# A change to a kernel

A Trainium2 kernel in raw Bass. Each change is traced through the code before it is run; then its result is given, and at the end why.

## The inputs

From the reference program:

~~~python
D_MODEL = 1024
BATCH = 1
SEQ = 1024
DEPTH = 2
ROPE_THETA = 10000.0
NORM_EPS = 1e-6
Q_BLOCK = 128
DIFF_HEADS = 4
DIFF_HEAD_DIM = 64
DIFF_QK_WIDTH = DIFF_HEADS * 2 * DIFF_HEAD_DIM
DIFF_WIDTH = DIFF_HEADS * 2 * DIFF_HEAD_DIM
DIFF_SUBLN_EPS = 1e-5
MLA_HEADS = 4
MLA_NOPE_DIM = 64
MLA_ROPE_DIM = 32
MLA_V_DIM = 64
MLA_Q_RANK = 256
MLA_KV_RANK = 128
MLA_WIDTH = MLA_HEADS * MLA_V_DIM
RET_HEADS = 4
RET_QK_DIM = 64
RET_V_DIM = 64
RET_CHUNK = 128
RET_QK_WIDTH = RET_HEADS * RET_QK_DIM
RET_WIDTH = RET_HEADS * RET_V_DIM
RET_GN_EPS = 1e-6
MIX_WIDTH = DIFF_WIDTH + MLA_WIDTH + RET_WIDTH
IN_SIZES = (DIFF_QK_WIDTH, DIFF_QK_WIDTH, DIFF_WIDTH,
            MLA_Q_RANK, MLA_KV_RANK, MLA_ROPE_DIM,
            RET_QK_WIDTH, RET_QK_WIDTH, RET_WIDTH, RET_WIDTH)
IN_COLS = sum(IN_SIZES)
FFN_HIDDEN = -(-8 * D_MODEL // (3 * 256)) * 256
kernel_name = "hybrid_diff_mla_retention_block"
_drawn_inputs = setup_inputs
def setup_inputs(seed: int = 0) -> dict:
    key = jax.random.key(seed)
    ks = jax.random.split(key, 24)
    f32 = jnp.float32
    L = DEPTH
    def dense(k, shape, fan_in):
        return jax.random.normal(k, shape, f32) * (fan_in ** -0.5)
    def gain(k, shape):
        return 1.0 + 0.01 * jax.random.normal(k, shape, f32)
    x = jax.random.normal(ks[0], (BATCH, SEQ, D_MODEL), f32)
    positions = (jnp.arange(SEQ, dtype=jnp.int32)[None, :]
                 + jax.random.randint(ks[1], (BATCH, 1), 0, 1024, dtype=jnp.int32))
    return {
        "x": x,
        "positions": positions,
        "attn_norm": gain(ks[2], (L, D_MODEL)),
        "w_in": dense(ks[3], (L, D_MODEL, IN_COLS), D_MODEL),
        "diff_lam_q1": 0.1 * jax.random.normal(ks[4], (L, DIFF_HEAD_DIM), f32),
        "diff_lam_k1": 0.1 * jax.random.normal(ks[5], (L, DIFF_HEAD_DIM), f32),
        "diff_lam_q2": 0.1 * jax.random.normal(ks[6], (L, DIFF_HEAD_DIM), f32),
        "diff_lam_k2": 0.1 * jax.random.normal(ks[7], (L, DIFF_HEAD_DIM), f32),
        "diff_subln": gain(ks[8], (L, 2 * DIFF_HEAD_DIM)),
        "mla_q_norm": gain(ks[9], (L, MLA_Q_RANK)),
        "mla_w_uq": dense(ks[10], (L, MLA_Q_RANK, MLA_HEADS * (MLA_NOPE_DIM + MLA_ROPE_DIM)), MLA_Q_RANK),
        "mla_kv_norm": gain(ks[11], (L, MLA_KV_RANK)),
        "mla_w_ukv": dense(ks[12], (L, MLA_KV_RANK, MLA_HEADS * (MLA_NOPE_DIM + MLA_V_DIM)), MLA_KV_RANK),
        "ret_gn_w": gain(ks[13], (L, RET_WIDTH)),
        "ret_gn_b": 0.01 * jax.random.normal(ks[14], (L, RET_WIDTH), f32),
        "w_out": dense(ks[15], (L, MIX_WIDTH, D_MODEL), MIX_WIDTH),
        "ffn_norm": gain(ks[16], (L, D_MODEL)),
        "w_gate": dense(ks[17], (L, D_MODEL, FFN_HIDDEN), D_MODEL),
        "w_up": dense(ks[18], (L, D_MODEL, FFN_HIDDEN), D_MODEL),
        "w_down": dense(ks[19], (L, FFN_HIDDEN, D_MODEL), FFN_HIDDEN),
        "final_norm": gain(ks[20], (D_MODEL,)),
    }
def setup_inputs(seed=0):
    import zlib
    import numpy as np
    out = dict(_drawn_inputs(seed))
    spreads = {}
    factors = {'attn_norm': 3.706,
     'diff_subln': 7.842,
     'mla_q_norm': 8.0,
     'mla_kv_norm': 8.0,
     'ret_gn_w': 8.0,
     'ret_gn_b': 8.0,
     'ffn_norm': 6.233,
     'final_norm': 5.914}
    for name, (base, spread) in spreads.items():
        noise = np.random.default_rng([zlib.crc32(name.encode()), seed]).standard_normal(out[name].shape)
        drawn = base * np.exp(spread * noise) if base else spread * noise
        out[name] = jnp.asarray(drawn.astype(out[name].dtype))
    for name, factor in factors.items():
        out[name] = (out[name] * factor).astype(out[name].dtype)
    return out
~~~

## The kernel

This version passes the check below. Parts that the changes do not touch are left out, as marked.

~~~python
import math
from contextlib import ExitStack
import numpy as np
import concourse.bass as bass
from concourse import mybir
F32 = mybir.dt.float32
F32R = mybir.dt.float32r
I32 = mybir.dt.int32
ALU = mybir.AluOpType
ACT = mybir.ActivationFunctionType
AX_X = mybir.AxisListType.X
P = 128
DEPTH = 2
SEQ = 1024
D = 1024
T = SEQ // P
KD = D // P
DESC = range(T - 1, -1, -1)
DIFF_HEADS, DIFF_DIM = 4, 64
MLA_HEADS, NOPE, ROPE, MLA_V = 4, 64, 32, 64
# ... lines 21 to 23 left out
RET_PAIRS = RET_HEADS // 2
# ... lines 25 to 27 left out
KH = KD // 2
# ... lines 29 to 41 left out
Z_MLA, Z_RET, Z_UNITS = 4 * T, 5 * T, 7 * T
ROPE_RET = 4 * T
# ... lines 44 to 46 left out
PT_RINGS = sum(groups_of_four(t) for t in range(T))
RING = 2 * KD + 4 * (T + PT_RINGS) + (T + 4 * (T + PT_RINGS)) + 2 * T + 2 * 2 * KD
PARTS = 4
# ... lines 50 to 53 left out
def diff_rings():
    ring, after = 2 * KD, {}
# ... lines 56 to 62 left out
PER = dict(
# ... lines 64 to 74 left out
    r_vlo=2 * T, r_take=2 * T, r_xz=2 * T, r_kzhi=2 * T, r_kzlo=2 * T, ri_done=2 * T, r_at=2 * T, r_athi=2 * T, r_atlo=2 * T,
# ... lines 76 to 123 left out
def hybrid_block_kernel(nc, x, positions, attn_norm, w_in, diff_lam_q1, diff_lam_k1, diff_lam_q2, diff_lam_k2,
# ... lines 125 to 133 left out
    KB = 1024
    HT, WSLOT, XREG, EREG, MREG, CREG = 0, 64 * KB, 128 * KB, 160 * KB, 176 * KB, 200 * KB
    def sb(name, shape, dt, at):
        return nc.alloc_sbuf_tensor_at(name, shape, dt, offset=base + at)
# ... lines 138 to 143 left out
    slots = [WSLOT, WSLOT + 32 * KB]
# ... lines 145 to 168 left out
    mpt_hi = [pt_hi, sb("mpt_hi1", [P, T, P], F32R, slots[1])]
    mpt_lo = [pt_lo, sb("mpt_lo1", [P, T, P], F32R, slots[1] + 4 * KB)]
    rope_a = [sb(f"rope_a{i}", [P, 4, 2, 32], F32, MREG + (8 + i) * KB) for i in range(2)]
    rope_b = [sb(f"rope_b{i}", [P, 4, 2, 32], F32, MREG + (10 + i) * KB) for i in range(2)]
    qk_rot = [sb(f"qk_rot{i}", [P, 4, 2, 64], F32, MREG + (12 + 2 * i) * KB) for i in range(2)]
    d_mx = [sb(f"d_mx{i}", [P, P], F32, MREG + 16 * KB + 512 * i) for i in range(2)]
    d_sum = [sb(f"d_sum{i}", [P, P], F32, MREG + 22 * KB + 512 * i) for i in range(2)]
    m_sum = [sb(f"m_sum{i}", [P, MLA_V], F32, slots[1] + 8 * KB + 256 * i) for i in range(2)]
    square_out = sb("square_out", [P, P], F32, MREG + 17 * KB)
    m_q = sb("m_q", [P, T, MLA_HEADS, MLA_QK], F32, MREG)
    m_k = sb("m_k", [P, T, MLA_HEADS, MLA_QK], F32, MREG + 12 * KB)
    m_z = [sb(f"m_z{u}", [P, MLA_COLS], F32, slots[1] + 16 * KB + 4 * MLA_COLS * u) for u in range(T)]
# ... lines 181 to 189 left out
    gn_w = sb("gn_w", [P, RET_W], F32, EREG + 2 * KB)
    gn_b = sb("gn_b", [P, RET_W], F32, EREG + 3 * KB)
    rt_hi = [sb(f"rt_hi{i}", [P, 3, P], F32R, HT + 12 * KB + 1536 * i) for i in range(3)]
    rt_lo = [sb(f"rt_lo{i}", [P, 3, P], F32R, HT + 17 * KB + 1536 * i) for i in range(3)]
    rk_hi = [sb(f"rk_hi{i}", [P, P], F32R, EREG + 10 * KB + 512 * i) for i in range(2)]
# ... lines 195 to 206 stand in the diff
    r_sum = [sb(f"r_sum{i}", [P, 2, RET_DIM], F32, MREG + 13 * KB + 512 + 512 * i) for i in range(2)]
    r_st2 = [sb(f"r_st2{i}", [P, 2, P], F32R, HT + (27 + i) * KB) for i in range(3)]
    r_gate = [sb(f"r_gate{i}", [P, P], F32, MREG + 17 * KB + 512 * i) for i in range(6)]
    r_norm = [sb(f"r_norm{i}", [P, P], F32, MREG + 20 * KB + 512 * i) for i in range(2)]
    r_mx = [sb(f"r_mx{i}", [P, P], F32, MREG + 21 * KB + 512 * i) for i in range(2)]
    rows, rows1 = sb("rows", [P, 4, D], F32, MREG), sb("rows1", [P, 4, D], F32, EREG)
    row_square = sb("row_square", [P, D], F32, MREG + 16 * KB)
# ... lines 214 to 216 left out
    ht_hi_raw = sb("ht_hi_raw", [P, KD, SEQ], F32, HT)
    ht_lo_raw = sb("ht_lo_raw", [P, KD, SEQ], F32, HT + 32 * KB)
    h_t2, h_t3, h_t4 = (h_part(f"h_t{i}", HT + (96 + 16 * (i - 2)) * KB) for i in (2, 3, 4))
    first, second = slice(0, 512), slice(512, SEQ)
    low, high = slice(0, KH), slice(KH, KD)
# ... lines 222 to 227 left out
    f12 = sb("f12", [P, KH, 512], F32, MREG)
    u1, u2, u3, a0, a1 = ([sb(f"{n}_{m}", [P, 512], F32, (MREG + 8 * KB, EREG + 12 * KB)[m] + 2 * i * KB) for m in range(2)]
                          for i, n in enumerate(("u_one", "u_two", "u_three", "act_zero", "act_one")))
    as2, as3, as4 = (sb(f"act_s{i}", [P, 512], F32, MREG + (18 + 2 * (i - 2)) * KB) for i in (2, 3, 4))
# ... lines 232 to 258 left out
    ident = keep("ident", [P, P])
# ... lines 260 to 276 left out
    xz = small(2, 4)
# ... lines 278 to 311 left out
    with ctx:
        ctx.enter_context(nc.allow_non_contiguous_dma(reason="columns of gains and positions, a few KB"))
        banks = ctx.enter_context(nc.psum_tensor("banks", [P, 8, 512], F32))
        S = {name: ctx.enter_context(nc.semaphore(name)) for name in PER}
# ... lines 316 to 323 left out
        NORM_BANKS = (4, 5, 6, 7)
        RET_INNER, RET_STATE, RET_OUT = (0, 1), 7, (2, 3)
        def tokens(t, n=1):
            return slice(t * P, (t + n) * P)
# ... lines 328 to 331 left out
        MLA_UNITS = MLA_HEADS * T
        MLA_STEPS = range(MLA_UNITS + 3)
        RET_UNITS = RET_PAIRS * T
        ret_unit_at = {(7 if n < T else 13) + n: n for n in range(RET_UNITS)}
# ... lines 336 to 342 left out
        def _(sp):
            sp.dma_start(consts[:], const_dram).then_inc(S["const_in"], 16)
            sp.dma_start(ident[:], const_dram[:, C_IDENT:C_IDENT + P]).then_inc(S["const_in"], 16)
            sp.dma_start(xz[:], const_dram[:, C_XZ:C_XZ + 8]).then_inc(S["const_in"], 16)
# ... lines 347 to 353 left out
            with sp.Fori(0, DEPTH) as L:
# ... lines 355 to 406 left out
                for h in range(MLA_HEADS):
                    for t in DESC:
                        a = DIFF_HEADS * T + h * T + (T - 1 - t)
                        store_mixed("o_out", a + 1, t, MIX_MLA + h * MLA_V, MLA_V, m_mx[a % 2][:], a)
                        if h * T + T - 1 - t == 9:
                            sp.wait_ge(S["z_done"], L * PER["z_done"] + Z_RET + T)
                            load_ret(1)
                        if h * T + T - 1 - t == 25:
                            sp.wait_ge(S["z_done"], L * PER["z_done"] + Z_UNITS)
                            load_out(0)
                sp.wait_ge(S["pv_done"], L * PER["pv_done"] + ATT_UNITS)
                arrives(decay[:], decay_dram.rearrange("p (a n) -> p a n", a=RET_PAIRS), "ret_in")
                arrives(gn_w[:], ret_gn_w[L].partition_broadcast(P), "ret_in")
                arrives(gn_b[:], ret_gn_b[L].partition_broadcast(P), "ret_in")
# ... lines 421 to 431 stand in the diff
                            f"x_back{half}")
                wgv = w_gate[L].rearrange("(k p) n -> p k n", p=P)
                wuv = w_up[L].rearrange("(k p) n -> p k n", p=P)
                wdv = w_down[L].rearrange("(h k p) (c n) -> h c p k n", h=2, p=P, c=2)
                def load_gu(m, g, name):
# ... lines 437 to 450 left out
                sp.sem_inc(S["passed"], 1)
                sp.wait_ge(S["tr_done"], L * PER["tr_done"] + RING)
# ... lines 453 to 481 left out
                sp.sem_inc(S["passed"], 1)
# ... lines 483 to 494 left out
                for i in range(A_RING, DN_STEPS):
                    sp.wait_ge(S["d_step"], L * PER["d_step"] + (i - A_RING + 1 + STEP_CREDIT))
                    if i == PAIRS - 1:
                        sp.sem_inc(S["passed"], 1)
# ... lines 499 to 517 left out
        def _(pe):
            pe.wait_ge(S["const_in"], 64)
            pe.wait_ge(S["ident_ok"], 2)
            pe.sem_inc(S["d_step"], STEP_CREDIT)
# ... lines 522 to 529 left out
            with pe.Fori(0, DEPTH) as L:
                ring, freed = [0], [0]
                def ring_empty():
                    if ring[0] > freed[0]:
                        pe.wait_ge(S["tr_free"], L * PER["tr_free"] + ring[0])
# ... lines 535 to 541 left out
                def transpose_rows(tiles, ready, count, blocks=range(KD)):
                    pe.wait_ge(S[ready], L * PER[ready] + count)
                    for k in blocks:
# ... lines 545 to 547 left out
                        tr.then_inc(S["tr_done"], 1)
                def project(u, t, chunk, w, n, parts=(0, 1)):
                    if 0 in parts:
                        pe.wait_ge(S["w_hi"], L * PER["w_hi"] + PARTS * (chunk + 1))
                        pe.wait_ge(S["w_lo"], L * PER["w_lo"] + chunk + 1)
                        if u > T:
                            pe.wait_ge(S["z_free"], L * PER["z_free"] + u)
                        elif u >= 2:
                            pe.wait_ge(S["z_free"], L * PER["z_free"] + u - 1)
# ... lines 557 to 599 left out
                def transpose_probs(tile, t):
                    for b in range(0, t + 1, 4):
# ... lines 602 to 604 left out
                        tr.then_inc(S["tr_done"], 1)
# ... lines 606 to 622 left out
                for a in DIFF_STEPS:
# ... lines 624 to 633 left out
                    if a >= T:
                        pe.wait_ge(S["z_free"], L * PER["z_free"] + min(DIFF_UNITS, a + T - 1))
# ... lines 636 to 638 left out
                def mla_transpose_latents(u):
# ... lines 640 to 643 left out
                    tr.then_inc(S["tr_done"], 1)
# ... lines 645 to 661 left out
                def mla_transpose(u):
# ... lines 663 to 669 left out
                    pe.transpose(bank[0:MLA_QK, P:2 * P], m_k[:, t, h, :], ident[:]).then_inc(S["tr_done"], 1)
# ... lines 671 to 708 left out
                def ret_project(a, part):
                    if a in ret_unit_at:
                        n = ret_unit_at[a]
                        project(Z_RET + n, n % T, CH_RET + n // T, w_ret, 4 * P, (part,))
                for a in MLA_STEPS:
                    if a < MLA_UNITS and a % T:
# ... lines 715 to 719 left out
                    if a < MLA_UNITS and a % T == 0:
                        mla_scores(a)
                    if a + T < MLA_UNITS:
                        mla_transpose(a + T)
                def ret_transpose(p, t):
# ... lines 725 to 732 stand in the diff
                ret_ready = {}
                def ret_inner(p, t):
                    n = p * T + t
                    pe.wait_ge(S["tr_free"], L * PER["tr_free"] + ret_ready[n])
                    if n >= 1:
                        pe.wait_ge(S["r_at"], L * PER["r_at"] + n)
# ... lines 739 to 743 left out
                    if t < T - 1:
# ... lines 745 to 747 left out
                        pe.wait_ge(S["r_vlo"], L * PER["r_vlo"] + n + 1)
# ... lines 749 to 752 left out
                def ret_output(p, t):
# ... lines 754 to 756 left out
                    pe.wait_ge(S["r_vlo"], L * PER["r_vlo"] + n + 1)
# ... lines 758 to 780 left out
                pe.wait_ge(S["z_free"], L * PER["z_free"] + Z_UNITS)
# ... lines 782 to 799 left out
                def gate_up(g, has_before):
                    for m in range(2):
                        order = gu_order(not has_before and m == 0)
                        for i, p in enumerate(order):
# ... lines 804 to 826 left out
                            if not has_before and m == 1 and p == 1:
                                pe.wait_ge(S["tr_free"], L * PER["tr_free"] + RING)
                                pe.sem_inc(S["passed"], 1)
# ... lines 830 to 858 left out
        def _(act):
# ... lines 860 to 866 left out
            with act.Fori(0, DEPTH) as L:
                ring = [0]
                def round_ring():
                    ring[0] += 1
                    act.wait_ge(S["tr_done"], L * PER["tr_done"] + ring[0])
# ... lines 872 to 882 left out
                def high_rows(half, gain, blocks=range(KD)):
                    for k in blocks:
                        r = round_ring()
                        act.activation(ht_hi[:, k, tokens(4 * half, 4)], banks[:, NORM_BANKS[r % 4], :], ACT.Copy,
                                       scale=gain[:, k:k + 1] if gain is not None else 1.0).then_inc(S["tr_hi"], 1)
                def weights(chunk, parts=range(PARTS)):
# ... lines 889 to 899 left out
                    step = KD // PARTS
# ... lines 901 to 912 left out
                def diff_v(u):
                    if Z_MLA <= u < Z_MLA + T:
                        act.wait_ge(S["z_done"], L * PER["z_done"] + u + 1)
                        act.activation(m_z[u - Z_MLA][:], banks[:, z_bank(u), 0:MLA_COLS], ACT.Copy).then_inc(S["z_free"], 1)
                    if 0 <= u < DIFF_UNITS:
# ... lines 918 to 920 left out
                        act.activation(dv[u % V_SLOTS][:, 0, :], banks[:, z_bank(u), 2 * P:3 * P], ACT.Copy).then_inc(S["v_hi"], 1)
                def diff_qk(u):
# ... lines 923 to 926 left out
                    act.activation(dk[:, :, tokens(t)], bank[:, 1], ACT.Copy).then_inc(S["tr_hi"], 1)
# ... lines 928 to 931 left out
                def high_probs(a, t, hi=pt_hi, behind=0):
                    for b in range(0, t + 1, 4):
# ... lines 934 to 937 left out
                        act.activation(hi[:, b:b + n, :], banks[:, TR_BANKS[r % 2], 0:n * P].rearrange("p (b n) -> p b n", n=P),
                                       ACT.Copy).then_inc(S["tr_hi"], 1)
# ... lines 940 to 972 left out
                def mla_squares(u):
                    z = m_z[u][:]
                    if u == 0:
                        act.wait_ge(S["z_free"], L * PER["z_free"] + Z_MLA + T)
# ... lines 977 to 983 left out
                def mla_high(u):
# ... lines 985 to 987 left out
                    act.activation(ct_hi[u % 2][:].rearrange("p b n -> p (b n)"), banks[:, TR_BANKS[r % 2], 0:3 * P], ACT.Copy).then_inc(S["tr_hi"], 1)
                def mla_up(u):
# ... lines 990 to 996 left out
                    act.activation(m_v[:, t, :, 0, :], kvb[:, :, NOPE:], ACT.Copy).then_inc(S["m_vhi"], 1)
                    act.activation(m_q[:, t, :, 0:NOPE], qb[:, :, 0:NOPE], ACT.Copy)
                    act.activation(m_k[:, t, :, 0:NOPE], kvb[:, :, 0:NOPE], ACT.Copy).then_inc(S["m_nope"], 1)
                def mla_qk(u):
# ... lines 1001 to 1003 left out
                    act.activation(mq_hi[:, tokens(t)], bank[:, 0:P], ACT.Copy, scale=MLA_SCALE)
                    act.activation(mk_hi[:, tokens(t)], bank[:, P:2 * P], ACT.Copy).then_inc(S["tr_hi"], 1)
# ... lines 1006 to 1014 left out
                def ret_gate_and_v(n):
# ... lines 1016 to 1019 left out
                    if n == 0:
                        act.wait_ge(S["z_free"], L * PER["z_free"] + Z_UNITS)
                    act.activation(rv[n % 5][:, :, 0, :], r_z[n][:, 2 * P:3 * P].rearrange("p (j d) -> p j d", j=2), ACT.Copy).then_inc(S["v_hi"], 1)
                    act.activation(r_gate[n % 6][:], r_z[n][:, 3 * P:4 * P], ACT.Silu)
                def ret_scaled(n):
                    act.wait_ge(S["rope_sum"], L * PER["rope_sum"] + ROPE_RET + n + 1)
                    if n >= 3:
# ... lines 1027 to 1033 stand in the diff
                    act.wait_ge(S["r_xz"], L * PER["r_xz"] + n + 1)
                    if n >= 2:
                        act.wait_ge(S["ri_done"], L * PER["ri_done"] + n - 1)
                        if rs_count(n - 1):
                            act.wait_ge(S["rs_done"], L * PER["rs_done"] + rs_count(n - 1))
                    act.activation(rk_hi[n % 2][:], r_xzt[n % 3][:, 2:4, :].rearrange("p a d -> p (a d)"), ACT.Copy)\
# ... lines 1040 to 1042 left out
                def ret_high(n):
# ... lines 1044 to 1046 left out
                    act.activation(rt_hi[n % 3][:].rearrange("p b n -> p (b n)"), banks[:, TR_BANKS[r % 2], 0:3 * P], ACT.Copy)\
                        .then_inc(S["tr_hi"], 1)
                def ret_inner(n):
                    act.wait_ge(S["r_at"], L * PER["r_at"] + n + 1)
                    if n >= 2:
                        act.wait_ge(S["ro_done"], L * PER["ro_done"] + n - 1)
                    act.activation(r_at_hi[n % 2][:], r_at[:], ACT.Copy).then_inc(S["r_athi"], 1)
                    if n % T < T - 1:
                        i = rs_count(n)
                        act.wait_ge(S["r_st"], L * PER["r_st"] + i + 1)
                        act.activation(r_st2[i % 3][:, 0, :], r_st[:], ACT.Copy).then_inc(S["r_sthi"], 1)
                for a in MLA_STEPS:
# ... lines 1059 to 1062 left out
                    if a in ret_unit_at:
                        n = ret_unit_at[a]
                        act.wait_ge(S["z_done"], L * PER["z_done"] + Z_RET + n + 1)
                        act.activation(r_z[n][:], banks[:, Z_BANK, :], ACT.Copy).then_inc(S["z_free"], 1)
# ... lines 1067 to 1089 left out
                def gu_high(m, g, names):
                    for name in names:
# ... lines 1092 to 1096 left out
                        act.activation(fw[m][name][0][:], fw[m][name][2][:], ACT.Copy).then_inc(S["f_hi"], 1)
                def evict_rows(dst, blocks):
                    for k in blocks:
                        r = round_ring()
                        st = act.activation(dst[:, k % KH, :], banks[:, NORM_BANKS[r % 4], :], ACT.Copy, scale=ffn_gain[:, k:k + 1])
                        st.then_inc(S["tr_free"], 1)
                def h_high(p, src):
                    act.activation(HX[p][0], src, ACT.Copy).then_inc(S["h_hi"], 1)
                gu_high(0, 0, HI_ORDER)
                for t in range(T):
                    square_rows(1, t, t, "out_add", T + t + 1)
                    if t == T - 3:
                        act.wait_ge(S["x_kept0"], L * PER["x_kept0"] + PER["x_kept0"])
                        evict_rows(f11, range(KH))
                        act.wait_ge(S["tr_free"], L * PER["tr_free"] + RING - 3 * KH)
                        h_high(1, f11[:])
                    if t == T - 2:
                        evict_rows(f21, range(KH, KD))
                        act.wait_ge(S["tr_free"], L * PER["tr_free"] + RING - 2 * KH)
                        h_high(2, f21[:])
                def gate_up(g, has_before, has_next):
                    for m in range(2):
# ... lines 1119 to 1125 left out
                        act.activation(u1[m][:], banks[:, 4 * m, :], ACT.Copy).then_inc(S["u_s1"], 1)
# ... lines 1127 to 1133 left out
                        if start:
                            evict_rows(f12, range(KH))
                            evict_rows(HX[3][2], range(KH, KD))
                            act.wait_ge(S["tr_free"], L * PER["tr_free"] + RING)
                            act.sem_inc(S["h_f32"], 1)
# ... lines 1139 to 1155 left out
                for i in range(DN_STEPS):
# ... lines 1157 to 1159 left out
                    act.activation(a[0][:], a[2][:], ACT.Copy).then_inc(S["da_hi"], 1)
# ... lines 1161 to 1168 left out
                    act.activation(b[0], src, ACT.Copy).then_inc(S["db_hi"], 1)
                    if i == PAIRS + B_RING - 1:
                        act.wait_ge(S["d_step"], L * PER["d_step"] + (PAIRS + STEP_CREDIT))
                        for j in range(4):
                            act.activation(d_s1[:, j, :], banks[:, j, :], ACT.Copy).then_inc(S["d_s1"], 1)
# ... lines 1174 to 1183 left out
        def _(dve):
# ... lines 1185 to 1211 left out
            with dve.Fori(0, DEPTH) as L:
                ring = [0]
# ... lines 1214 to 1250 left out
                def rotate(z, a, b, t):
                    dve.tensor_tensor(a[:].rearrange("p v s d -> p (v s) d"), z.rearrange("p (v d) -> p v d", d=32),
                                      cos_d[:, t, :].unsqueeze(1).to_broadcast([P, 8, 32]), ALU.mult)
                    return dve.tensor_tensor(b[:], z.rearrange("p (v s d) -> p v s d", v=4, s=2)[:, :, ::-1, :],
                                             sin_d[:, t].unsqueeze(1).to_broadcast([P, 4, 2, 32]), ALU.mult)
                def diff_rotate(u):
# ... lines 1257 to 1259 left out
                    dve.wait_ge(S["v_hi"], L * PER["v_hi"] + u + 1)
                    if u >= 2:
                        dve.wait_ge(S["rope_sum"], L * PER["rope_sum"] + u - 1)
                    rotate(bank[:, 0:2 * P], rope_a[u % 2], rope_b[u % 2], tile_of(u)).then_inc(S["rope_ab"], 1)
                    v = u % V_SLOTS
                    dve.tensor_tensor(dv[v][:, 1, :], bank[:, 2 * P:3 * P], dv[v][:, 0, :].bitcast(F32), ALU.subtract)\
                        .then_inc(S["z_free"], 1)
# ... lines 1267 to 1305 left out
                def take_output(dst, bank, width):
                    dve.tensor_reduce(dst, bank[:, 0:2 * width].rearrange("p (c d) -> p d c", c=2), AX_X, ALU.add).then_inc(S["o_free"], 1)
# ... lines 1308 to 1327 left out
                def mla_latents(u):
# ... lines 1329 to 1337 left out
                    if u >= 2:
                        dve.wait_ge(S["tr_done"], L * PER["tr_done"] + ring[0])
# ... lines 1340 to 1358 left out
                def mla_low(u):
# ... lines 1360 to 1362 left out
                    dve.scalar_tensor_tensor(mq_lo[:, tokens(t)], bank[:, 0:P], MLA_SCALE, mq_hi[:, tokens(t)].bitcast(F32),
                                             ALU.mult, ALU.subtract)
                    dve.tensor_tensor(mk_lo[:, tokens(t)], bank[:, P:2 * P], mk_hi[:, tokens(t)].bitcast(F32), ALU.subtract)\
                        .then_inc(S["tr_free"], 1)
                def mla_sum(a):
                    if 0 <= a < MLA_UNITS:
# ... lines 1369 to 1372 left out
                def mla_take(a):
                    if 0 <= a < MLA_UNITS:
# ... lines 1375 to 1377 left out
                for u in range(T + 4):
                    if u >= 4:
                        mla_low(u - 4)
                    if 1 <= u <= T:
                        mla_low_latents(u - 1)
                    if u < T:
                        mla_latents(u)
# ... lines 1385 to 1404 stand in the diff
                    r = low_ring()
                    dve.tensor_tensor(rt_lo[n % 3][:].rearrange("p b n -> p (b n)"), banks[:, TR_BANKS[r % 2], 0:3 * P],
                                      rt_hi[n % 3][:].rearrange("p b n -> p (b n)").bitcast(F32), ALU.subtract).then_inc(S["tr_free"], 1)
                def ret_inner(n):
                    p = n // T
# ... lines 1410 to 1414 left out
                    dve.tensor_tensor(r_at[:].rearrange("p (j n) -> p j n", j=2), banks[:, 0:2, 0:P], decay[:, p, :].rearrange("p (j n) -> p j n", j=2), ALU.mult).then_inc(S["r_at"], 1)
                    if n % T < T - 1:
# ... lines 1417 to 1421 left out
                        if n % T == 0:
                            st = dve.tensor_copy(r_st[:], banks[:, RET_STATE, 0:P])
                        else:
                            st = dve.scalar_tensor_tensor(r_st[:], r_st[:], cd[:, p:p + 1], banks[:, RET_STATE, 0:P], ALU.mult, ALU.add)
                        st.then_inc(S["r_st"], 1)
                def ret_moments(n):
# ... lines 1428 to 1431 left out
                    dve.tensor_reduce(r_sum[b][:], banks[:, RET_OUT[0]:RET_OUT[1] + 1, 0:P].rearrange("p j (c d) -> p j d c", c=2),
                                      AX_X, ALU.add).then_inc(S["r_take"], 1)
                    dve.wait_ge(S["r_take"], L * PER["r_take"] + n + 1)
                    for j in range(2):
                        st = dve.bn_stats(bn[:, b, j, :], r_sum[b][:, j, :])
                    st.then_inc(S["r_bn"], 1)
                    dve.wait_ge(S["r_bn"], L * PER["r_bn"] + n + 1)
                    dve.sem_inc(S["passed"], 1)
                    for j in range(2):
                        st = dve.bn_aggr(mv[:, b, j, :], bn[:, b, j, :])
                    st.then_inc(S["r_mv"], 1)
                def ret_normed(n):
# ... lines 1444 to 1447 left out
                    for j in range(2):
                        st = dve.tensor_scalar(r_norm[b][:, 64 * j:64 * j + 64], r_sum[b][:, j, :],
                                               mv[:, b, j, 0:1], r_rs[:, b, j:j + 1], ALU.subtract, ALU.mult)
                    st.then_inc(S["r_on"], 1)
                for a in MLA_STEPS:
                    mla_take(a - 3)
                    if a < MLA_UNITS and a % T:
                        negated_max(2 * DIFF_UNITS + a, a, 0, tile_of(a))
                    if 0 <= a - 1 < MLA_UNITS:
                        low_probs(tile_of(a - 1), mpt_hi[(a - 1) % 2], mpt_lo[(a - 1) % 2])
                    if a < MLA_UNITS and a % T == 0:
                        negated_max(2 * DIFF_UNITS + a, a, 0, tile_of(a))
# ... lines 1460 to 1467 stand in the diff
                    if 2 <= n < RET_UNITS + 2:
                        ret_inner(n - 2)
# ... lines 1470 to 1476 stand in the diff
                    dve.wait_ge(S[f"fw_in{m}"], L * PER[f"fw_in{m}"] + g * 64 + 64)
                    if has_before and not (m == 1 and isinstance(g, int) and g == 0):
                        dve.wait_ge(S["gu3"], L * PER["gu3"] + g * 2 + (m - 1))
                    a11, a12, a22, s1, s2, s3, s4 = (fw[m][n][2][:] for n in ("a11", "a12", "a22", "s1", "s2", "s3", "s4"))
                    done = L * PER["f_sum"] + g * 8 + 4 * m
                    dve.tensor_tensor(s1, fw_a21[m][:], a22, ALU.add).then_inc(S["f_sum"], 1)
# ... lines 1483 to 1492 left out
                for q in range(2 * T):
# ... lines 1494 to 1498 left out
                    dve.tensor_tensor(X[:, t, cols], X[:, t, cols], banks[:, q % 4, :], ALU.add).then_inc(S["out_add"], 1)
# ... lines 1500 to 1524 left out
                def gate_up(g, has_before, has_next):
                    for m in range(2):
# ... lines 1527 to 1534 left out
                        dve.tensor_tensor(u2[m][:], u1[m][:], b[1], ALU.add).then_inc(S["u_s2"], 1)
# ... lines 1536 to 1538 left out
                        dve.tensor_tensor(u3[m][:], u1[m][:], b[1], ALU.add).then_inc(S["u_s3"], 1)
                        after("gu5", g, m, 1)
                        after("u_s3", g, m, 1)
                        dve.tensor_tensor(u1[m][:], u3[m][:], b[2], ALU.add).then_inc(S["u_u1"], 1)
# ... lines 1543 to 1548 left out
                        dve.tensor_tensor(u2[m][:], u2[m][:], b[2], ALU.add).then_inc(S["u_c"], 1)
                def activation_sums(g):
# ... lines 1551 to 1554 left out
                    dve.tensor_tensor(a1[0][:], a1[0][:], a1[1][:], ALU.add).then_inc(S["a_sum"], 1)
# ... lines 1556 to 1583 left out
                def take_down(p):
# ... lines 1585 to 1588 left out
                    for j in range(4):
                        left, right = slice(0, 512), slice(512, D)
                        if p == 6:
                            dve.wait_ge(S["d_s1"], L * PER["d_s1"] + 4)
                            dve.tensor_tensor(d_s2[:, j, :], d_s1[:, j, :], banks[:, 4 + j, :], ALU.add).then_inc(S["d_s2"], 1)
                        elif p == 2:
                            dve.tensor_tensor(X[:, j, left], X[:, j, left], banks[:, j, :], ALU.add).then_inc(S["d_x11"], 1)
                        elif p == 7:
                            dve.tensor_tensor(d_s1[:, j, :], d_s1[:, j, :], banks[:, 4 + j, :], ALU.add).then_inc(S["d_s3"], 1)
                        elif p == 5:
                            dve.wait_ge(S["d_x2"], L * PER["d_x2"] + 8)
                            dve.tensor_tensor(X[:, 4 + j, right], X[:, 4 + j, right], banks[:, j, :], ALU.add).then_inc(S["d_x22"], 1)
# ... lines 1601 to 1603 left out
                        elif p == 3:
                            dve.wait_ge(S["d_x12"], L * PER["d_x12"] + 4)
                            dve.wait_ge(S["d_x11"], L * PER["d_x11"] + 4)
                            dve.tensor_tensor(X[:, j, right], X[:, j, right], banks[:, j, :], ALU.add).then_inc(S["x_done"], 1)
# ... lines 1608 to 1626 left out
        def _(pool):
# ... lines 1628 to 1631 left out
            with pool.Fori(0, DEPTH) as L:
                def inverse_roots(norm, groups, done):
                    squared = norm * T
                    for i, (start, end) in enumerate(groups):
# ... lines 1636 to 1640 left out
                        pool.sem_inc(S["passed"], 1)
                        pool.tensor_scalar(row_ms[:, cols], row_ss[:, cols], 1.0 / D, NORM_EPS, ALU.mult, ALU.add).then_inc(S["n_ms"], 1)
                        pool.wait_ge(S["n_ms"], L * PER["n_ms"] + done + i + 1)
                        inverse_root(row_rstd[:, cols], row_ms[:, cols]).then_inc(S["n_rstd"], 1)
                def weights(chunk, parts=range(PARTS)):
# ... lines 1646 to 1652 left out
                    step = KD // PARTS
                    for i in parts:
                        pool.wait_ge(S["w_hi"], L * PER["w_hi"] + PARTS * chunk + i + 1)
                        k = slice(i * step, (i + 1) * step)
                        st = pool.tensor_tensor(w[1][:, k, :], w[2][:, k, :], w[0][:, k, :].bitcast(F32), ALU.subtract)
                        if i == PARTS - 1:
                            st.then_inc(S["w_lo"], 1)
                inverse_roots(0, [(4, T), (0, 4)], 0)
                weights(0)
                def rotation(n, a, b, dst, copies):
                    pool.wait_ge(S["rope_ab"], L * PER["rope_ab"] + n + 1)
                    a, b = (x[:].rearrange("p v s d -> p v (s d)").unsqueeze(2).to_broadcast([P, 4, copies, 64]) for x in (a, b))
                    return pool.tensor_tensor(dst[:] if copies > 1 else dst[:].unsqueeze(2), a, b, ALU.add)
                def diff_rotation(u):
                    if not 0 <= u < DIFF_UNITS:
                        return
                    if u >= 2:
                        pool.wait_ge(S["tr_done"], L * PER["tr_done"] + qk_ring[u - 2])
                    rotation(u, rope_a[u % 2], rope_b[u % 2], qk_rot[u % 2], 2).then_inc(S["rope_sum"], 1)
                def diff_root(a):
# ... lines 1673 to 1676 left out
                    pool.sem_inc(S["passed"], 1)
                    pool.tensor_scalar(o_ms[:, b], o_ss[:, b], 1.0 / (2 * DIFF_DIM), SUBLN_EPS, ALU.mult, ALU.add).then_inc(S["o_ms"], 1)
# ... lines 1679 to 1688 left out
                for a in DIFF_STEPS:
# ... lines 1690 to 1693 left out
                    elif a == (CH_UKV - 2) * T + 1:
                        pool.wait_ge(S["w_in1"], L * PER["w_in1"] + 16 * 10)
                        pool.sem_inc(S["passed"], 1)
# ... lines 1697 to 1701 left out
                def mla_roots(t):
# ... lines 1703 to 1705 left out
                    pool.sem_inc(S["passed"], 1)
                    pool.tensor_scalar(m_msq[:, b, 0:1], m_ss[:, b, 0:1], 1.0 / Q_RANK, NORM_EPS, ALU.mult, ALU.add)
                    pool.tensor_scalar(m_msq[:, b, 1:2], m_ss[:, b, 1:2], 1.0 / KV_RANK, NORM_EPS, ALU.mult, ALU.add).then_inc(S["m_ms"], 2)
# ... lines 1709 to 1715 left out
                    pool.tensor_tensor(m_k[:, t, :, NOPE:], mk_a[:].rearrange("p s d -> p (s d)").unsqueeze(1).to_broadcast([P, MLA_HEADS, ROPE]),
                                       mk_b[:].rearrange("p s d -> p (s d)").unsqueeze(1).to_broadcast([P, MLA_HEADS, ROPE]), ALU.add)\
                        .then_inc(S["m_krope"], 1)
                def mla_q_rotation(t):
                    u = T - 1 - t
                    pool.wait_ge(S["m_qab"], L * PER["m_qab"] + u + 1)
                    pool.tensor_tensor(m_q[:, t, :, NOPE:], mq_a[:].rearrange("p h s d -> p h (s d)"), mq_b[:].rearrange("p h s d -> p h (s d)"),
                                       ALU.add).then_inc(S["m_qrope"], 1)
# ... lines 1724 to 1728 left out
                for step in range(MLA_UNITS + 3):
                    a = step - 3
                    if a >= 0:
                        pool.wait_ge(S["inv_sum"], L * PER["inv_sum"] + DIFF_UNITS + a + 1)
                        pool.wait_ge(S[f"mix_out{a % 2}"], L * PER[f"mix_out{a % 2}"] + 16 * ((DIFF_UNITS + a) // 2))
# ... lines 1734 to 1739 stand in the diff
                def rs_count(n):
                    return n - n // T
                def ret_low_k(n):
                    b = n % 2
                    pool.wait_ge(S["r_kzhi"], L * PER["r_kzhi"] + n + 1)
                    pool.tensor_tensor(rk_lo[b][:], r_xzt[n % 3][:, 2:4, :].rearrange("p a d -> p (a d)"), rk_hi[b][:].bitcast(F32), ALU.subtract)\
                        .then_inc(S["r_kzlo"], 1)
                def ret_inner(n):
                    pool.wait_ge(S["r_athi"], L * PER["r_athi"] + n + 1)
                    pool.tensor_tensor(r_at_lo[n % 2][:], r_at[:], r_at_hi[n % 2][:].bitcast(F32), ALU.subtract).then_inc(S["r_atlo"], 1)
# ... lines 1750 to 1754 left out
                def ret_root(n):
                    b = n % 2
                    pool.wait_ge(S["r_mv"], L * PER["r_mv"] + n + 1)
                    pool.sem_inc(S["passed"], 1)
                    pool.tensor_scalar(r_ms[:, b, :], mv[:, b, :, 1], GN_EPS, None, ALU.add).then_inc(S["r_ms"], 1)
                    pool.wait_ge(S["r_ms"], L * PER["r_ms"] + n + 1)
                    inverse_root(r_rs[:, b, :], r_ms[:, b, :]).then_inc(S["r_rstd"], 1)
                def ret_finish(n):
# ... lines 1763 to 1769 left out
                    pool.tensor_tensor(r_mx[b][:], r_mx[b][:], gn_b[:, cols], ALU.add).then_inc(S["r_gb"], 1)
# ... lines 1771 to 1803 left out
                def add_down(p):
# ... lines 1805 to 1807 left out
                    for j in range(4):
                        pool.wait_ge(S[taken], L * PER[taken] + j + 1)
                        if p == 6:
                            pool.tensor_tensor(X[:, j, 512:D], X[:, j, 512:D], d_s2[:, j, :], ALU.add).then_inc(S["d_x12"], 1)
                        else:
                            for cols in (slice(0, 512), slice(512, D)):
                                pool.tensor_tensor(X[:, 4 + j, cols], X[:, 4 + j, cols], d_s1[:, j, :], ALU.add).then_inc(S["d_x2"], 1)
# ... lines 1815 to 1822 left out
            for i, t in enumerate(NORM_TILES):
                col = slice(t, t + 1)
                pool.wait_ge(S["f_sq"], i + 1)
                pool.tensor_scalar(row_ms[:, col], row_ss[:, col], 1.0 / D, NORM_EPS, ALU.mult, ALU.add).then_inc(S["f_ms"], 1)
# ... lines 1827 to 1854 left out
~~~

## The check

Each version is built for the chip and then run in the instruction-level simulator with its race detector on. The run must end, and the outputs must be finite and agree with the reference within bounds. A version can fail by a data race, a semaphore race, a deadlock, NaN or inf, wrong values, a read of memory that it has not written, or a refusal by the build. The simulator fills memory that was never written with NaN and refuses most reads of bytes that still belong to an earlier tile. The race detector takes semaphore waits and drains, with what follows from them, as order. Queue order serves between TensorE's matmuls and transposes, except in the row-tile case below; on another engine it does not order a compute instruction's write after an earlier compute instruction's read, whatever the distance. It also counts as data races, when nothing orders them, two engines on one PSUM bank and 32-partition quadrant, reads included; two matmuls from different row tiles of one tiling mode into one bank and quadrant; and two Pool instructions in which different Q7 cores both read or both write the same 16 partitions, the cores being counted from each operand's start partition. A wait on an engine's compute instruction covers its earlier compute instructions. Most reads of SBUF or PSUM bytes last written under another tensor's name are refused, padding included.

## Change 1, to the kernel above

~~~diff
--- before.py
+++ after.py
@@ -195,12 +195,12 @@
     rk_lo = [sb(f"rk_lo{i}", [P, P], F32R, EREG + 11 * KB + 512 * i) for i in range(2)]
     rv = [sb(f"rv{i}", [P, 2, 2, RET_DIM], F32R, HT + (22 + i) * KB) for i in range(5)]
     r_z = [sb(f"r_z{n}", [P, 4 * P], F32, slots[1] + (16 + 2 * n) * KB if n < T else
-              slots[1] + (10 + 2 * (n - T)) * KB if n < T + 3 else MREG + 2 * (n - T - 3) * KB) for n in range(2 * T)]
-    r_ab = [(sb(f"r_a{i}", [P, 4, 2, 32], F32, HT + (38 + 2 * i) * KB),
-             sb(f"r_b{i}", [P, 4, 2, 32], F32, HT + (39 + 2 * i) * KB)) for i in range(3)]
-    r_rot = [sb(f"r_rot{i}", [P, 4, 64], F32, HT + (32 + i) * KB) for i in range(3)]
+              slots[1] + (12 + 2 * (n - T)) * KB if n < T + 2 else MREG + (2 * (n - T - 3) if n > T + 2 else 10) * KB)
+           for n in range(2 * T)]
+    r_ab = (sb("r_a", [P, 4, 2, 32], F32, slots[1] + 8 * KB + 512), sb("r_b", [P, 4, 2, 32], F32, slots[1] + 9 * KB + 512))
+    r_rot = [z[:, 0:2 * P].rearrange("p (v d) -> p v d", v=4) for z in r_z]
     r_xzt = [sb(f"r_xzt{i}", [P, 4, 64], F32, HT + (35 + i) * KB) for i in range(3)]
-    r_at = sb("r_at", [P, 2 * P], F32, MREG + 10 * KB)
+    r_at = sb("r_at", [P, 2 * P], F32, HT + 38 * KB)
     r_at_hi = [sb(f"r_at_hi{i}", [P, 2 * P], F32R, HT + (8 + i) * KB) for i in range(2)]
     r_at_lo = [sb(f"r_at_lo{i}", [P, 2 * P], F32R, HT + (10 + i) * KB) for i in range(2)]
     r_st = sb("r_st", [P, P], F32, MREG + 13 * KB)
@@ -421,11 +421,13 @@
                 sp.wait_ge(S["mix_out0"], L * PER["mix_out0"] + PER["mix_out0"])
                 sp.wait_ge(S["mix_out1"], L * PER["mix_out1"] + PER["mix_out1"])
                 arrives(mixed_rows[:, :, 0:MIX_RET], mixed_dram.rearrange("(t p) d -> p t d", p=P)[:, :, 0:MIX_RET], "mix_in")
-                sp.wait_ge(S["v_hi"], L * PER["v_hi"] + ROPE_RET + T + 3)
-                sp.wait_ge(S["r_vlo"], L * PER["r_vlo"] + T + 3)
-                sp.wait_ge(S["rope_ab"], L * PER["rope_ab"] + ROPE_RET + T + 3)
+                sp.wait_ge(S["r_xz"], L * PER["r_xz"] + T + 2)
+                sp.wait_ge(S["r_vlo"], L * PER["r_vlo"] + T + 2)
+                sp.sem_inc(S["passed"], 1)
+                sp.wait_ge(S["tr_done"], L * PER["tr_done"] + RING - 2 * 2 * KD - RET_UNITS + T + 2)
                 load_out(1)
                 sp.wait_ge(S["x_saved"], L * PER["x_saved"] + 16)
+                sp.sem_inc(S["passed"], 1)
                 for half in range(2):
                     sp.wait_ge(S["tr_done"], L * PER["tr_done"] + RING - 2 * 2 * KD + (half + 1) * KD)
                     arrives(X[:, 4 * half:4 * half + 4, :], x_dram.rearrange("(t p) d -> p t d", p=P)[:, 4 * half:4 * half + 4, :],
@@ -725,8 +727,8 @@
                     n = p * T + t
                     pe.wait_ge(S["r_xz"], L * PER["r_xz"] + n + 1)
                     bank = take_ring()
-                    pe.transpose(bank[:, tokens(0)], r_rot[n % 3][:, 0:2, :].rearrange("p a d -> p (a d)"), ident[:])
-                    pe.transpose(bank[:, tokens(1)], r_rot[n % 3][:, 2:4, :].rearrange("p a d -> p (a d)"), ident[:])
+                    pe.transpose(bank[:, tokens(0)], r_rot[n][:, 0:2, :].rearrange("p a d -> p (a d)"), ident[:])
+                    pe.transpose(bank[:, tokens(1)], r_rot[n][:, 2:4, :].rearrange("p a d -> p (a d)"), ident[:])
                     pe.transpose(bank[:, tokens(2)], r_xzt[n % 3][:, 0:2, :].rearrange("p a d -> p (a d)"), ident[:])\
                         .then_inc(S["tr_done"], 1)
                     ret_ready[n] = ring[0]
@@ -1027,7 +1029,7 @@
                         act.wait_ge(S["tr_done"], L * PER["tr_done"] + ret_ring + n - 2)
                         act.wait_ge(S["r_kzlo"], L * PER["r_kzlo"] + n - 2)
                     for i in range(4):
-                        st = act.activation(r_xzt[n % 3][:, i, :], r_rot[n % 3][:, i, :], ACT.Copy, scale=xz[:, n // T, i:i + 1])
+                        st = act.activation(r_xzt[n % 3][:, i, :], r_rot[n][:, i, :], ACT.Copy, scale=xz[:, n // T, i:i + 1])
                     st.then_inc(S["r_xz"], 1)
                 ret_ring = RING - 2 * 2 * KD - 2 * T
                 def ret_high_k(n):
@@ -1385,20 +1387,14 @@
                     if 2 <= u < T + 2:
                         mla_up(u - 2)
                 def ret_rotate(n):
-                    if n == 0:
-                        dve.wait_ge(S["z_free"], L * PER["z_free"] + Z_UNITS)
-                    if n >= 3:
-                        dve.wait_ge(S["rope_sum"], L * PER["rope_sum"] + ROPE_RET + n - 2)
-                    rotate(r_z[n][:, 0:2 * P], r_ab[n % 3][0], r_ab[n % 3][1], n % T).then_inc(S["rope_ab"], 1)
+                    dve.wait_ge(S["z_free"], L * PER["z_free"] + Z_RET + n + 1)
+                    if n:
+                        dve.wait_ge(S["rope_sum"], L * PER["rope_sum"] + ROPE_RET + n)
+                    rotate(r_z[n][:, 0:2 * P], r_ab[0], r_ab[1], n % T).then_inc(S["rope_ab"], 1)
+                def ret_low_v(n):
                     dve.wait_ge(S["v_hi"], L * PER["v_hi"] + ROPE_RET + n + 1)
                     dve.tensor_tensor(rv[n % 5][:, :, 1, :], r_z[n][:, 2 * P:3 * P].rearrange("p (j d) -> p j d", j=2),
                                       rv[n % 5][:, :, 0, :].bitcast(F32), ALU.subtract).then_inc(S["r_vlo"], 1)
-                    if n >= 3:
-                        dve.wait_ge(S["tr_done"], L * PER["tr_done"] + ring[0])
-                        dve.wait_ge(S["r_xz"], L * PER["r_xz"] + n - 2)
-                    dve.wait_ge(S["rope_ab"], L * PER["rope_ab"] + ROPE_RET + n + 1)
-                    dve.tensor_tensor(r_rot[n % 3][:], r_ab[n % 3][0][:].rearrange("p v s d -> p v (s d)"),
-                                      r_ab[n % 3][1][:].rearrange("p v s d -> p v (s d)"), ALU.add).then_inc(S["rope_sum"], 1)
                 def rs_count(n):
                     return n - n // T
                 def ret_low(n):
@@ -1460,8 +1456,10 @@
                     if a + T < MLA_UNITS:
                         mla_low(a + T)
                     mla_sum(a - 1)
+                    if a - 1 in ret_unit_at:
+                        ret_rotate(ret_unit_at[a - 1])
                     if a > MLA_UNITS:
-                        ret_rotate(a - MLA_UNITS - 1)
+                        ret_low_v(a - MLA_UNITS - 1)
                 for n in range(1, RET_UNITS + 4):
                     if 1 <= n <= RET_UNITS:
                         ret_low(n - 1)
@@ -1470,7 +1468,7 @@
                     if n >= 4:
                         ret_normed(n - 4)
                     if n + 1 < RET_UNITS:
-                        ret_rotate(n + 1)
+                        ret_low_v(n + 1)
                     if 3 <= n < RET_UNITS + 3:
                         ret_moments(n - 3)
                 def gu_sums(m, g, has_before):
@@ -1734,6 +1732,11 @@
                         pool.wait_ge(S["o_free"], L * PER["o_free"] + DIFF_UNITS + a + 1)
                         pool.tensor_tensor(m_mx[a % 2][:], m_sum[a % 2][:], inv_sum[:, a % 4, 0:1].to_broadcast([P, MLA_V]), ALU.mult)\
                             .then_inc(S["o_out"], 1)
+                    if step - 1 in ret_unit_at:
+                        n = ret_unit_at[step - 1]
+                        pool.wait_ge(S["rope_ab"], L * PER["rope_ab"] + ROPE_RET + n + 1)
+                        pool.tensor_tensor(r_rot[n], r_ab[0][:].rearrange("p v s d -> p v (s d)"),
+                                           r_ab[1][:].rearrange("p v s d -> p v (s d)"), ALU.add).then_inc(S["rope_sum"], 1)
                     for p in range(RET_PAIRS):
                         if 0 <= step - ROUND_RET[p] < PARTS:
                             weights(CH_RET + p, [step - ROUND_RET[p]])
~~~

### Trace

1. The hunks, in order.
   - Tensors: `r_z[8]` and `r_z[9]` move to slots[1]+12 and +14 KB, and `r_z[10]` to MREG+10 KB. Three `r_ab` pairs become one pair at slots[1]+8.5 and +9.5 KB. `r_rot[n]` becomes columns 0:256 of `r_z[n]`. `r_at` moves from MREG+10 KB to HT+38 KB.
   - SP: waits before `load_out(1)` change to `r_xz`, `r_vlo` and `tr_done`; two `passed` increments are added.
   - PE and ACT: `r_rot[n % 3]` becomes `r_rot[n]`.
   - DVE: `ret_rotate` keeps the two products and moves into the MLA steps. `ret_low_v` keeps the value part. The sum and three waits leave.
   - Pool: gains the sum and its `rope_sum` increment.

2. Space in slots[1]. `mpt_lo[1]` ends at 8 KB and the two `m_sum` tiles of 256 bytes end at 8.5 KB. `r_a` is 4*2*32*4 = 1024 bytes, so 8.5 to 9.5 KB; `r_b` ends at 10.5 KB. `r_z[8]` occupies 12 to 14 KB and `r_z[9]` 14 to 16 KB, where `r_z[0]` begins. No other printed MLA or retention tensor overlaps them. Names on left-out lines could lie at 8.5 to 10 KB; they cannot be settled here.

3. Does `r_z[10]` at MREG+10 KB overwrite a live `m_q`? A tile of `m_q` is 4*96*4 = 1536 bytes, so bytes 10240 to 12288 touch tiles 6 and 7. The order is descending: tile 7 of head 3 is u=24, tile 6 is u=25. `mla_transpose(a + T)` reads them at a=16 and a=17. ACT writes `r_z[10]` at a=23, after `z_done` for Z_RET+11. That wait covers earlier PE instructions, the a=17 transposes included. The overlap is ordered. `r_z[11]` to `r_z[15]` keep MREG+0 to +10 KB.

4. `r_at` at HT+38 KB takes 1 KB, the former place of `r_a0`; no other new tensor is there. Its first write multiplies PE's banks 0 and 1, so it follows PE's first inner matmuls and the earlier queue entries. ACT reads it after `r_at`, Pool after `r_athi`. It lies in block 1, columns from 512 on, of the later `ht_lo`. The rewrite waits in `ret_inner` and the mixed-row low writes are left out; nothing printed reduces their waits.

5. First rotation. `ret_unit_at` has keys 7 to 14 for n=0..7 and 21 to 28 for n=8..15. DVE at a=8 handles n=0 and waits `z_free` ≥ Z_RET+1 = 41. ACT's `r_z[0]` eviction at a=7 makes that increment. ACT's diff and latent counts precede it, so 41 names this eviction. DVE writes both products, and the second increments `rope_ab` to 33. Pool at step 8 waits for 33 and writes `r_rot[0]`, raising `rope_sum` to 33.

6. Can the single `r_ab` pair be overwritten too early? For n=1, DVE waits `rope_sum` ≥ 32+1, exactly the sum of n=0. For n=8, at a=22, it waits for 40, the sum of n=7. For n=15, at a=29, it waits for 47. Every reuse follows Pool's preceding read. Both loops run 35 steps, so all 16 units execute. The n≥3 rule disappears because one pair now uses an n≥1 rule.

7. Is Pool's write of `r_rot[n]` in `r_z[n]` safe? The old columns 0:256 are read only by the two DVE products, covered by `rope_ab`. ACT and DVE read columns 256:384 for values, and Silu reads 384:512. These bytes are disjoint. Every later read uses the same underlying `r_z[n]`. Shapes are [128,4,64] on both sides, F32 in SBUF, legal for Pool. The two Pool inputs and the output start at partition 0, so the core mapping is unchanged.

8. Consumers. `ret_scaled(n)` waits `rope_sum` ≥ 32+n+1, then ACT reads `r_rot[n]` and increments `r_xz`. PE waits `r_xz` ≥ n+1 before transposing, so it is also behind the Pool sum. The removed DVE waits on `tr_done` and `r_xz` protected the three-slot rotation buffer; sixteen distinct buffers need no such reuse wait. `rv` writes still wait `v_hi`. The low transpose work follows `low_ring`, whose body is left out.

9. The earlier `rope_sum` lets ACT pass its first scaled wait sooner, so `r_xzt` at HT+35 KB loses an indirect order behind DVE step 33. Does it meet MLA data? `ret_gate_and_v(0)` still waits for Z_UNITS, but the ACT placement and the MLA operand addresses are left out. The concern remains unproved and cannot carry a failure verdict.

10. Deadlock. At Pool step 8 the chain is DVE a=8, ACT a=7, PE projection at a=7. That projection needs Pool's low weights, whose last part is at ROUND_RET[0]+3. ACT must also supply the high parts before its wait at a=7, but the ROUND_RET values are left out. A schedule in step with ACT finishes at or before step 7. The second pair needs completion by 21, and its first Pool wait comes at step 22. No printed cycle appears.

11. `load_out(1)` starts the reuse of slots[1], which now holds `r_ab` as well as `r_z[0]` to `r_z[9]`. RING-32-16+T+2 is the ring number of transpose n=9; 32 is 2*2*KD and 16 is RET_UNITS. `r_xz` ≥ 10 covers ACT's scaled reads, and `r_vlo` ≥ 10 covers DVE's value reads. It also covers all DVE rotations, which precede the final retention loop. Silu's exact place relative to scaling is left out.

12. Does SP also cover Pool's last `r_ab` read, n=15 at step 29? Neither r_xz nor r_vlo at 10 names it. SP earlier stores MLA output 31, after `o_out` from Pool step 34. A wait on a compute instruction covers the engine's earlier compute instructions, so the step-29 read is complete. The full `mix_out` waits follow the same store sequence. This closes the less obvious overwrite.

13. The new `tr_done` wait needs only transpose 9, independent of `load_out(1)`. Each semaphore it uses has one incrementing engine in this phase. `rope_sum` now has Pool as its sole ret producer, continuing Pool's diff count. The `passed` increments alter no printed threshold.

14. The riskiest printed place is the shared rotation pair, whose bytes the output weights reuse, closed by SP's store of MLA output 31 and by `r_vlo`. Left-out placements, especially the early `r_xzt` write, leave uncertainty, but the printed lines lead to no certain fault. The forecast is a pass.

Verdict before the run: it passes the check (chance of passing: 70 in 100).

### Result

The version passed the check.

## Why change 1 passed

A near version read memory that it had not written, or went out of bounds:

~~~text
RuntimeError: Attempt to read data for sbuf tensor r_z10_209 (id: 166) accessed memory that's potentially conflicting with
  - r_at_220 (line 137, 
~~~

From that version to this one:

~~~diff
--- before.py
+++ after.py
@@ -201,5 +201,5 @@
     r_rot = [z[:, 0:2 * P].rearrange("p (v d) -> p v d", v=4) for z in r_z]
     r_xzt = [sb(f"r_xzt{i}", [P, 4, 64], F32, HT + (35 + i) * KB) for i in range(3)]
-    r_at = sb("r_at", [P, 2 * P], F32, MREG + 10 * KB)
+    r_at = sb("r_at", [P, 2 * P], F32, HT + 38 * KB)
     r_at_hi = [sb(f"r_at_hi{i}", [P, 2 * P], F32R, HT + (8 + i) * KB) for i in range(2)]
     r_at_lo = [sb(f"r_at_lo{i}", [P, 2 * P], F32R, HT + (10 + i) * KB) for i in range(2)]
~~~

The easiest place to break is MREG+10 KB. The change puts `r_z[10]` there through `else 10) * KB`, on bytes 10240 to 12288. `r_rot[10]` is a view of columns 0:256, bytes 10240 to 11264. `r_at` is `[P, 2 * P]` in F32, 1024 bytes, and at its old offset it would cover exactly those.

The rotated values have a long life. Pool writes them at step 24, and ACT's scaling and PE's transposes for n=10 read them in the retention phase. DVE writes `r_at` from `ret_inner(0)` on, after its MLA loop. `r_at = sb("r_at", [P, 2 * P], F32, HT + 38 * KB)` keeps the bytes apart.

The near version differs only in that line, and its message names `r_z10` as the tensor read and `r_at` as the conflicting one. The reader is likely ACT's scaling, because the value and gate columns start at byte 11264 and PE's transposes wait for `r_xz`. The deciding rule comes from the check and the message: most reads of bytes last written under another tensor's name are refused. Before the change `r_z[10]` lay at slots[1]+14 KB, so no printed retention tensor shared the bytes of `r_at`; `m_q`, which covers them too, belongs to the MLA part.

The single `r_ab` pair is kept right by `dve.wait_ge(S["rope_sum"], L * PER["rope_sum"] + ROPE_RET + n)`.

On a chip. No chip run of this version is shown, and a pass in the simulator leaves that open.

The trace in hindsight. Steps 5 to 8 and 12 carried the pass: the handshakes order the moved sum, and SP's store of MLA output 31 covers the last `r_ab` read. Step 3 placed `r_z[10]` and step 4 moved `r_at`, but neither tested the old `r_at` bytes against the new tile, the near version's fault.

Step 5 is false in "ACT's diff and latent counts precede it": DVE makes the 32 diff increments of `z_free` and ACT the 8 latent ones. The threshold 41 is right.

Steps 2, 4, 8, 9, 10 and 11 leaned on left-out lines, and step 10 guessed the weight schedule. For the simulator, the run settles the slots[1] overlap, early `r_xzt` write, weight schedule and Silu doubts.

To carry over. When a tile is moved onto another tensor's offset and a result with a long life is kept in it, compare byte ranges with the old occupant from the tile's first write to its last read.
